# A change to a kernel

A Trainium2 kernel in raw Bass. Each change is traced through the code before it is run; then its result is given, and at the end why.

## The inputs

From the reference program:

~~~python
D_MODEL = 1024
BATCH = 1
SEQ = 512
DEPTH = 1
EPS = 1e-6
NEG = -1e30
A_HEADS = 8
A_KV_HEADS = 2
A_HEAD_DIM = 64
WINDOW = 128
BLOCK = 128
N_BUCKETS = 32
MAX_DISTANCE = 128
B_HEADS = 8
Q_LORA = 384
KV_LORA = 256
NOPE_DIM = 64
ROPE_DIM = 32
V_DIM = 64
ROPE_THETA = 10000.0
A_WIDTH = A_HEADS * A_HEAD_DIM
B_WIDTH = B_HEADS * V_DIM
MIX_WIDTH = A_WIDTH + B_WIDTH
IN_SPLITS = (A_WIDTH, A_KV_HEADS * A_HEAD_DIM, A_KV_HEADS * A_HEAD_DIM, Q_LORA, KV_LORA, ROPE_DIM)
IN_WIDTH = sum(IN_SPLITS)
N_EXPERTS = 16
EXPERT_FF = 1024
CAPACITY_FACTOR = 2
GRID_W = 64
CTX_LEN = 256
N_MIXERS = 2
A_HEADS_2 = 4
A_DK = 128
A_DV = 256
N_DIR = 2
CHUNK = 64
D_FF = 2816
A_PROJ = 2 * A_HEADS_2 * A_DK + A_HEADS_2 * A_DV + D_MODEL + 2 * N_DIR * A_HEADS_2
N_A = sum(1 for i in range(DEPTH) if i % N_MIXERS == 0)
N_B = DEPTH - N_A
_drawn_inputs = setup_inputs
def setup_inputs(seed=0):
    out = dict(first_inputs(seed))
    for name, value in second_inputs(seed + 1).items():
        if name != "x":
            out[name + "_2"] = value
    return out
def setup_inputs(seed=0):
    import zlib
    import numpy as np
    out = dict(_drawn_inputs(seed))
    spreads = {}
    factors = {'a_sink': 8.0,
     'b_mod_2': 3.183,
     'g_mix_2': 3.853,
     'g_ffn_2': 5.35,
     'a_head_gain_2': 8.0,
     'f_b_conv_2': 8.0}
    for name, (base, spread) in spreads.items():
        noise = np.random.default_rng([zlib.crc32(name.encode()), seed]).standard_normal(out[name].shape)
        drawn = base * np.exp(spread * noise) if base else spread * noise
        out[name] = __import__('jax').numpy.asarray(drawn.astype(out[name].dtype))
    for name, factor in factors.items():
        out[name] = (out[name] * factor).astype(out[name].dtype)
    return out
~~~

## The kernel

This version passes the check below. Parts that the changes do not touch are left out, as marked.

~~~python
from contextlib import ExitStack
import math
import numpy as np
import concourse.bass as bass
from concourse import mybir
F32 = mybir.dt.float32
F32R = mybir.dt.float32r
ALU = mybir.AluOpType
ACT = mybir.ActivationFunctionType
AX = mybir.AxisListType
P = 128
S = 512
D = 1024
NT = S // P
KD = D // P
HALF = 512
AH, AKV, AD = 8, 2, 64
CQ, CKV, ROPE, NOPE, VD = 384, 256, 32, 64, 64
BH, BW = 8, 96
# ... lines 20 to 22 left out
NEXP, CAP, PAIRS = 16, 64, 8
# ... lines 24 to 27 left out
CTXN = 256
NCT = CTXN // P
ALLN = CTXN + S
# ... lines 31 to 33 left out
SLOT = 2048
# ... lines 35 to 38 left out
XR = 24576
PERS = 28672
T16 = 33280
Z = 37376
QKV = 43136
SPARE = 51328
WORDS = 53190
SHARED = {
# ... lines 47 to 53 stand in the diff
    "dve_moe": "x_selcur x_onehot x_GT x_xe_d x_xT_d x_gcol x_act x_ye_d x_ylo x_add",
    "pe_mlstm": "pe_kr pe_rg pe_mb pe_Ms pe_St pe_Mo pe_yT pe_w2",
    "pe_ffn": "pe_hF pe_up pe_dn",
    "act_stats": "ssq1 rs1s sqBq sqBk st2s sqA sqG rO2 ssq2 rs2s ssq3 rs3s rsAs rsMs ssq4 rs4s ssq5 rs5s",
# ... lines 58 to 64 stand in the diff
    "pool_mlstm": "vone kp dmm qs yo",
    "pool_ffn": "hl gl_lo",
    "dve_stats": "rs1e rs1 stA stA_e stA_r stC_e stC_r st2r st2e st2i rO1 rO3 rs2e rs2 rs3e rs3 rsAe rsA rsMe rsM rs4e rs4 rs5h rs5e rs5",
    "dve_setup": "csil0 ones cols0 cols cols2 bvec qcols",
# ... lines 69 to 75 stand in the diff
    "pe_ctx": "pe_hcT pe_vc",
    "dve_proj": "xs hT hT_m hcT_m gsel0 gsel plo wg_lo gl gc gabs lf bc cc mm bm Gr Mn cn ql v_d mcol Rb",
# ... lines 78 to 90 left out
    def inc(self, name, key=0, by=1):
        shared = SEM_OF.get(name, name)
        self.count[shared] = self.count.get(shared, 0) + by
        self.here[name, key] = self.count[shared]
        return self.sem(name), by
    def at(self, name, key=0):
        return self.sem(name), self.value(name, key)
# ... lines 98 to 102 left out
def constants():
    ident = np.eye(P, dtype=np.float32)
    slot = np.tile(np.arange(1, CAP + 1, dtype=np.float32), (P, 1))
    slotc = (np.arange(P) % CAP + 1).astype(np.float32)[:, None]
    pos = np.arange(S, dtype=np.float32)
    freqs = (10000.0 ** (-np.arange(0, ROPE, 2, dtype=np.float32) / ROPE)).astype(np.float32)
    ang = (pos[:, None] * freqs[None, :]).astype(np.float32)
# ... lines 110 to 117 left out
    hot[bucket[inside], np.nonzero(inside)[0]] = 1.0
    outside = np.tile(np.where(inside, 0.0, NEG).astype(np.float32), (P, 1))
# ... lines 120 to 126 stand in the diff
    vc_dram = nc.dram_tensor("ctx_values_dram", (P, NCT * HALF), F32, kind="Internal").ap()
    bvec_dram = nc.dram_tensor("bias_rows_dram", (AH, P, S), F32, kind="Internal").ap()
    ctx = ExitStack()
    with ctx:
        M = Marks(nc, ctx, known)
        inc, at = M.inc, M.at
        base = -(-nc.sbuf_base // 32) * 32
        SB = ctx.enter_context(nc.sbuf_tensor("sb", [P, WORDS], F32))
# ... lines 135 to 142 left out
        CONV = place("conv", SPARE, 3 * S, F32)
        PS = ctx.enter_context(nc.psum_tensor("ps", [P, 8 * HALF], F32))
        def sb(off, *shape):
            n = int(np.prod(shape))
            v = SB[:, off:off + n]
            if len(shape) == 2:
                return v.rearrange("p (a b) -> p a b", a=shape[0])
            if len(shape) == 3:
                return v.rearrange("p (a b c) -> p a b c", a=shape[0], b=shape[1])
            return v
        def view(v, *shape):
            return v.rearrange("p (a b) -> p a b", a=shape[0])
        def bank(b, n=HALF):
            return PS[:, b * HALF:b * HALF + n]
# ... lines 157 to 161 left out
        ident, slot_row, slot_col, cosT, sinT = small(P), small(CAP), small(1), small(4, 16), small(4, 16)
        col1, col2 = small(P), small(P)
# ... lines 164 to 170 left out
        ssq, rs = small(16), small(16)
# ... lines 172 to 175 left out
        mc = small(2, 48)
        gs1, gs2, gsc = small(8), small(8), small(8)
        wr = small(KD, 16)
# ... lines 179 to 183 left out
        sm4 = small(8)
        aff = small(NT, 16)
        posT = small(NT, 16)
        tmp64 = small(NT, 16)
        max8 = small(2, 8)
# ... lines 189 to 191 left out
        MODROW = where[0]
        modrow = small(3, HALF)
        vrow = small(2, P)
        csil = small(KD, 32)
# ... lines 196 to 203 left out
        x_res = sb(XR, NT, D)
# ... lines 205 to 213 left out
        bias = sb(QKV + 4096, AH, 384)
# ... lines 215 to 218 left out
        oT_hi = [R_LOW[:, 8192 + k * S:8192 + (k + 1) * S] for k in range(4)] \
            + [place(f"r_oh{k}", o, S, F32R)[:, :] for k, o in enumerate((Z + 4096, Z + 4608, Z + 5120, SPARE))]
# ... lines 221 to 224 left out
        pB = [sb(o, S) for o in (SPARE, SPARE + S, SPARE + 2 * S, Z + 4096)]
# ... lines 226 to 228 left out
        qkT_hi, qkT_lo = ([[place(f"r_{part}{j}{h}", o + 1024 * n + 512 * j, S, F32R)[0:BW, :] for j in range(2)]
                           for h, o in enumerate((Z, Z + 2048, RING + 6 * SLOT, RING + 7 * SLOT))] for n, part in enumerate(("bh", "bl")))
# ... lines 231 to 233 left out
        rO = mxA[:, 0:8]
        h2 = sb(Z, NT, D)
# ... lines 236 to 241 stand in the diff
        SLOT_AT = [RING + SLOT * n for n in range(12)] + [T16, T16 + SLOT]
        RING_AT = SLOT_AT[10:14] + [MODROW, QKV + 6144] + SLOT_AT[0:10]
        ring = [sb(o, 2, D) for o in RING_AT]
        posr = place("r_posr", TABS, S, F32R)[0:16, :]
        selcur = place("r_selcur", SELCUR, P, F32R)[0:16, :]
        h2hi = [place(f"r_h2hi{t}", QKV + t * D, D, F32R) for t in range(NT)]
        h2lo = [place(f"r_h2lo{t}", Z + t * D, D, F32R) for t in range(NT)]
# ... lines 249 to 255 left out
        GT = place("r_gt", SPARE, S, F32R)
        sil = act = sb(SPARE + 512, S)
        onehot = view(place("r_onehot", SPARE + 1024, NT * P, F32R)[:, :], NT)
# ... lines 259 to 263 left out
        krc = sb(SPARE, NCT, MH * MDK)
        xc = [sb(SLOT_AT[6], D), sb(SLOT_AT[6] + D, D)]
        hcT = sb(SLOT_AT[7], KD, CTXN)
# ... lines 267 to 356 left out
        bank_of = {}
        EXPERT_ORDER = [("g", 0), ("u", 0), ("g", 1), ("u", 1), ("y", 0), ("y", 1)]
        @block.tensor
        def _(pe):
            owner = {}
            turn = [0]
            def claim(b, *freed_by):
                for m in owner.get(b, ()):
                    pe.wait_ge(*at(*m))
                owner[b] = freed_by
                return b
            def nb(key, *freed_by, banks=8):
                b = turn[0] % banks
                turn[0] += 1
                bank_of[key] = claim(b, *freed_by)
                return b
# ... lines 373 to 380 left out
            for t in range(NT):
                pe.wait_ge(*at(f"x_in{t}"))
                half, odd = divmod(t, 2)
                for k in range(KD):
# ... lines 385 to 387 left out
                    tr = pe.transpose(bank(b)[:, (k % 2) * 256 + odd * P:(k % 2) * 256 + (odd + 1) * P],
# ... lines 389 to 391 left out
            def keep_busy(b, count):
                for _ in range(count):
                    pe.matmul(bank(b), ident, x_res[:, 0, 0:HALF], start=True, stop=True)
# ... lines 395 to 425 left out
            for j in range(10):
                freed = ("qT_" + "da"[j % 2], j) if j < 4 else ("kz", 3) if j == 4 else ("cT", j - 5)
                b = nb(("T", j), freed)
                for t in range(NT):
# ... lines 430 to 434 left out
                    tr = pe.transpose(bank(b)[:, t * P:(t + 1) * P], src, ident)
# ... lines 436 to 451 left out
            def mod_half(m):
                k, half = divmod(m, 2)
                pe.wait_ge(*at(f"w_mod{m % 5}", m))
                for j2 in range(6):
                    r, j = divmod(6 * half + j2, 4)
                    mm = pe.matmul(PS[32 * j:32 * j + 32, (5 + r) * HALF:(6 + r) * HALF], csil[:, k, :],
                                   w_mod[m % 5][:, j2 * HALF:(j2 + 1) * HALF], start=(k == 0), stop=(k == KD - 1),
                                   skip_group_check=True)
# ... lines 460 to 465 left out
            for b in range(8):
# ... lines 467 to 473 left out
                for i in range(4):
                    x = nb(("At", b, i), ("ptA_" + "da"[i % 2], (b, i)), banks=5)
                    pe.wait_ge(*at("Ap", (b, i)))
                    for kk in range(nk):
                        tr = pe.transpose(bank(x)[:, kk * P:(kk + 1) * P], pA[:, 4 * (b % 2) + i, kk * P:(kk + 1) * P], ident)
# ... lines 479 to 508 left out
            def turn_mod():
                for r in range(3):
                    x = fixed(5 + r, ("mc", r), ("mc", r))
                    pe.wait_ge(*at("modrow", r))
                    for q in range(4):
                        tr = pe.transpose(bank(x)[:, q * P:(q + 1) * P], modrow[:, r, q * P:(q + 1) * P], ident)
# ... lines 515 to 518 left out
            def b_heads(h):
                for j, src in enumerate((qb, kb)):
                    x = fixed(5 + j, ("bT", h, j), (("ql_b", "kl_b")[j], h))
                    for t in range(NT):
                        tr = pe.transpose(PS[0:BW, x * HALF + t * P:x * HALF + (t + 1) * P], src[:, t, h * BW:(h + 1) * BW], ident)
                    tr.then_inc(*inc("pe_bT", (h, j)))
            def first_heads():
# ... lines 526 to 528 left out
                for t in range(NT):
# ... lines 530 to 532 left out
                    for h in range(2):
                        for j, src in enumerate((qb, kb)):
                            x = bank_of["bT", h, j]
                            tr = pe.transpose(PS[0:BW, x * HALF + t * P:x * HALF + (t + 1) * P], src[:, t, h * BW:(h + 1) * BW], ident)
# ... lines 537 to 547 left out
            def b_values(g):
                x = fixed(7, ("Bo", g), ("oTb", g))
                for kk in range(NT):
                    for e in range(2):
# ... lines 552 to 554 left out
                        mm = pe.matmul(PS[64 * e:64 * e + 64, x * HALF:x * HALF + 256], vb[:, kk, h * VD:(h + 1) * VD],
                                       pT[g % 2][e][:, kk, :], start=(kk == 0), stop=(kk == NT - 1), skip_group_check=True)
# ... lines 557 to 569 left out
            for u in range(32):
# ... lines 571 to 574 left out
                for kk in range(NT):
                    tr = pe.transpose(bank(x)[:, kk * P:(kk + 1) * P], pB[u % 4][:, kk * P:(kk + 1) * P], ident)
                tr.then_inc(*inc("pe_Bt", u))
                if u == 24:
                    turn_mod()
                if u % 8 in (0, 3) and u < 24:
                    b_heads(u // 8 * 2 + u % 8 // 3 + 2)
# ... lines 582 to 589 stand in the diff
                        if t == 0 and hf == 0:
                            pe.wait_ge(*at("wol", k))
                            pe.wait_ge(*at("oTl", k))
# ... lines 593 to 602 stand in the diff
                        o = k % 2 * CTXN + tt * P
                        tr = pe.transpose(bank(x)[:, o:o + P], xc[tt][:, k * P:(k + 1) * P], ident)
                    if k % 2:
                        tr.then_inc(*inc("pe_hcT", k // 2))
            def turn_affinities():
                x2 = nb("affT", ("affT", 0), banks=7)
                pe.wait_ge(*at("aff"))
# ... lines 610 to 619 stand in the diff
                        mm = pe.matmul(bank(bank_of["vc", tt]), hcT[:, k, tt * P:(tt + 1) * P], w_vc[:, k, :],
                                       start=(k == 0), stop=(k == KD - 1))
                        if k == KD // 2 - 1 and tt == NCT - 1:
# ... lines 623 to 665 stand in the diff
            tr.then_inc(*inc("pe_posT"))
            def gather(i):
                pe.wait_ge(*at("x_onehot", i))
                for hf in range(2):
                    claim(6 + hf, ("x_xe_" + "da"[hf], i))
                    for t in range(NT):
                        if i == 0:
                            pe.wait_ge(*at("h2hi", t))
                            pe.wait_ge(*at("h2lo", t))
                        for part in (h2hi, h2lo):
                            mm = pe.matmul(bank(6 + hf), onehot[:, t, :], part[t][:, hf * HALF:(hf + 1) * HALF],
                                           start=(t == 0 and part is h2hi), stop=(t == NT - 1 and part is h2lo))
                    mm.then_inc(*inc("x_pe_xe", (i, hf)))
                claim(5, ("x_gcol", i))
                for t in range(NT):
                    mm = pe.matmul(bank(5, 16), onehot[:, t, :].bitcast(F32), aff[:, t, :], start=(t == 0), stop=(t == NT - 1))
                mm.then_inc(*inc("x_pe_g", i))
            def turn_xe(i):
                pe.wait_ge(*at("x_xe_d", i))
                pe.wait_ge(*at("x_xe_a", i))
                for j in range(2):
                    claim(6 + j, ("x_xT_" + "da"[j], i))
                    for q in range(4):
                        tr = pe.transpose(bank(6 + j)[:, q * P:(q + 1) * P], xe[:, 512 * j + q:512 * (j + 1):4], ident)
                    tr.then_inc(*inc("x_pe_xT", (i, j)))
            def turn_act(i, e):
                claim(3, ("x_aT", (i, e)))
                pe.wait_ge(*at("x_act", (i, e)))
                for fb in range(4):
                    tr = pe.transpose(bank(3)[:, fb * P:(fb + 1) * P], act[:, fb:512:4], ident)
# ... lines 696 to 769 left out
            for t in range(NT):
# ... lines 771 to 774 left out
                for k in range(KD):
                    x = nb(("hT", k), ("hT_a" if k in T_ACT else "hT", k)) if t == 0 else bank_of["hT", k]
                    tr = pe.transpose(bank(x)[:, t * P:(t + 1) * P], xn[:, t, k * P:(k + 1) * P], ident)
                    if t == NT - 1:
                        tr.then_inc(*inc("pe_hT", k))
            def first_keys():
# ... lines 781 to 789 left out
                for k in range(KD):
                    pe.wait_ge(*at(("hT_l", "hT_m")[k % 2], k))
                    for h in range(2):
                        mm = pe.matmul(bank(bank_of["kl", h]), w_h[:, k, h * P:(h + 1) * P], hT_lo[k], start=False, stop=(k == KD - 1),
                                       skip_group_check=True)
# ... lines 795 to 814 left out
            def m_turn_keys(h):
                x = nb(("kr", h), ("kr", h))
                pe.wait_ge(*at("kl", h))
                for n in range(NT):
                    tr = pe.transpose(bank(x)[:, n * P:(n + 1) * P], kTm[:, h, n * P:(n + 1) * P], ident)
                tr.then_inc(*inc("pe_kr", h))
            def m_columns():
# ... lines 822 to 825 left out
                for n, rows in enumerate(blocks):
                    tr = pe.transpose(bank(x)[:, n * 36:(n + 1) * 36], rows, ident[0:36, 0:36])
# ... lines 828 to 1051 left out
        def _(eng):
            act_ = nc.scalar.activation
            def copy(o, i_, scale=1.0, bias=0.0):
                return act_(o, i_, ACT.Identity, bias=bias, scale=scale)
            v1 = vrow[:, 0, :]
            eng.wait_ge(*at("vrow0"))
            def rows(dst, r, name, n):
                eng.dma_start(dst[r:r + n, :], I[name].rearrange("a (r c) -> (a r) c", c=P)).then_inc(*inc("vec1_in", "last", 16))
# ... lines 1060 to 1069 left out
            def x_turned(half, ks):
                for k in ks:
                    eng.wait_ge(*at("pe_xT", (half, k | 1)))
                    copy(xT_hi[k][:, half * 256:(half + 1) * 256], bank(4 * half + k // 2)[:, (k % 2) * 256:(k % 2 + 1) * 256],
                         scale=col1[:, C_LN1 + k:C_LN1 + k + 1]).then_inc(*inc("xT_h", (half, k)))
# ... lines 1075 to 1134 left out
            for n in range(4):
                g, e = divmod(n, 2)
                copy(kz[64 * e:64 * e + 64, g, :], bank(bank_of["T", 4])[64 * g:64 * g + 64, :],
                     scale=col2[64 * g:64 * g + 64, C_AK:C_AK + 1]).then_inc(*inc("kz", n))
# ... lines 1139 to 1155 left out
            for b in range(8):
# ... lines 1157 to 1170 left out
                for e in range(2):
                    a = copy(oT[:, 2 * g + e, n * P:(n + 1) * P], bank(bank_of["Ao", b])[:, e * P:(e + 1) * P],
                             scale=col1[:, C_OA + 2 * g + e:C_OA + 2 * g + e + 1])
# ... lines 1174 to 1210 left out
            def b_out(g):
# ... lines 1212 to 1216 left out
                copy(oT[:, 4 + g // 2, g % 2 * 256:(g % 2 + 1) * 256], bank(bank_of["Bo", g], 256),
                     scale=col1[:, C_OB + g // 2:C_OB + g // 2 + 1]).then_inc(*inc("oTb", g))
# ... lines 1219 to 1227 left out
            for r in range(3):
                eng.wait_ge(*at("pe_mod", 15))
# ... lines 1230 to 1251 left out
            for k in range(4, KD):
                wo_round(k)
# ... lines 1254 to 1283 stand in the diff
                        if tt:
                            eng.wait_ge(*at("ssqc", tt - 1))
                        act_(sb(SLOT_AT[7], D), xc[tt], ACT.Square, accum_out=ssq[:, 12 + tt:13 + tt]).then_inc(*inc("ssqc", tt))
                if t == 1:
# ... lines 1288 to 1298 stand in the diff
            def x_rows(i):
# ... lines 1300 to 1304 left out
            def y_rows(i, e):
                eng.wait_ge(*at("x_used", 24 * i + 16 + 4 * e + 3))
                b = 1 + e
                copy(ye[64 * e:64 * e + 64, 0:HALF], PS[0:64, b * HALF:(b + 1) * HALF]).then_inc(*inc("x_ye_a", (i, e)))
# ... lines 1309 to 1536 left out
            for q, (kind, j) in enumerate(PIECES):
# ... lines 1538 to 1541 left out
                for f in (2 * j, 2 * j + 1) if kind == "up" else ():
# ... lines 1543 to 1547 left out
                    copy(conv[:, f % 3, :], bank(bank_of["gate", f]), scale=col2[:, C_CONV + NF + f:C_CONV + NF + f + 1],
                         bias=col2[:, C_BCONV + f:C_BCONV + f + 1]).then_inc(*inc("cv1", f))
# ... lines 1550 to 1567 left out
        def _(eng):
# ... lines 1569 to 1799 left out
            mean_eps(rO[:, 4:8], bank(7, 4), HALF).then_inc(*inc("rO1", 1))
# ... lines 1801 to 1815 stand in the diff
                o = x_res[:, t, hf * HALF:(hf + 1) * HALF]
                if part:
                    eng.wait_ge(*at("x1", (t, 0, hf)))
                eng.wait_ge(*at("pe_wo", (t, part, hf)))
                ve.scalar_tensor_tensor(o, bank(bank_of["wo", t, part, hf]), rO[:, 4 * part + t:4 * part + t + 1], o,
                                        ALU.mult, ALU.add).then_inc(*inc("x1", (t, part, hf)))
# ... lines 1822 to 1824 left out
            for t in range(NT):
                c = slice(4 + t, 5 + t)
                if t == 1:
                    eng.wait_ge(*at("ssqc", NCT - 1))
                    mean_eps(rs[:, 12:14], ssq[:, 12:14], D).then_inc(*inc("rsce"))
                for hf in range(2):
                    x1_add(t, 1, hf)
# ... lines 1832 to 1858 stand in the diff
            ve.reciprocal(sm4[:, 4:8], sm4[:, 4:8]).then_inc(*inc("lgr"))
            eng.wait_ge(*at("lgr"))
            ve.tensor_tensor(aff, tmp64, sm4[:, 4:8].unsqueeze(2).broadcast_to([P, NT, 16]), ALU.mult).then_inc(*inc("aff"))
            h2_rest(3)
            eng.wait_ge(*at("affT"))
            for r in range(CAP // 8):
                if r:
                    eng.wait_ge(*at("topk", 2 * r - 1))
                ve.max(max8[0:16, r % 2, :], work).then_inc(*inc("topk", 2 * r))
                eng.wait_ge(*at("topk", 2 * r))
                ve.match_replace(work, max8[0:16, r % 2, :], work, -1.0).then_inc(*inc("topk", 2 * r + 1))
            eng.wait_ge(*at("topk", 2 * (CAP // 8) - 1))
            ve.tensor_scalar(sel, work, 0.0, None, ALU.is_lt).then_inc(*inc("sel"))
            eng.wait_ge(*at("sel"))
            ve.tensor_tensor_scan(scan16, ones[0:16, 0:1].broadcast_to([16, S]), sel, 0.0, ALU.mult, ALU.add).then_inc(*inc("slots"))
            eng.wait_ge(*at("slots"))
            ve.tensor_tensor(posr, scan16, sel, ALU.mult).then_inc(*inc("pos"))
            eng.wait_ge(*at("pe_posT"))
            ve.tensor_copy(posT, bank(bank_of["posT"], 64).rearrange("p (t e) -> p t e", t=NT)).then_inc(*inc("posT"))
            eng.wait_ge(*at("posT"))
            def choose(i):
# ... lines 1880 to 1882 left out
                for e in range(2):
                    a = ve.tensor_tensor(onehot[:, :, e * CAP:(e + 1) * CAP],
                                         posT[:, :, 2 * i + e:2 * i + e + 1].broadcast_to([P, NT, CAP]),
# ... lines 1886 to 2014 left out
                ve.tensor_tensor_scan(TM, CC, CC, 0.0, ALU.max, ALU.max).then_inc(*inc("mm"))
# ... lines 2016 to 2221 left out
            for q, (kind, j) in enumerate(PIECES):
# ... lines 2223 to 2235 left out
                if (kind, j) in (("down", 2), ("down", 5)):
# ... lines 2237 to 2239 left out
                    for t in range(NT):
                        for hf in range(2):
                            eng.wait_ge(*at("pe_dn", (j, t, hf)))
                            gated_add(bank(bank_of["dn", group, t, hf]), 1, t, hf, "x3", (group, t, hf)).then_inc(*inc("x3", (group, t, hf)))
                            if group and hf == 0:
                                o = x_res[:, t, 0:HALF]
                                eng.wait_ge(*at("ssq5", (t, 0)))
                                mean_eps(rs[:, 8 + t:9 + t], ssq[:, 8 + t:9 + t], D).then_inc(*inc("rs5h", t))
                                ve.tensor_tensor(o, o, gfin[:, 0:HALF], ALU.mult).then_inc(*inc("xg", t))
                        if group:
                            c, o = slice(8 + t, 9 + t), x_res[:, t, HALF:D]
                            eng.wait_ge(*at("rs5h", t))
                            eng.wait_ge(*at("ssq5", (t, 1)))
                            ve.scalar_tensor_tensor(rs[:, c], ssq[:, 12 + t:13 + t], 1.0 / D, rs[:, c], ALU.mult, ALU.add).then_inc(*inc("rs5e", t))
                            eng.wait_ge(*at("rs5s", t))
                            ve.reciprocal(rs[:, c], rs[:, c]).then_inc(*inc("rs5", t))
                            eng.wait_ge(*at("rs5", t))
                            ve.scalar_tensor_tensor(o, o, rs[:, c], gfin[:, HALF:D], ALU.mult, ALU.mult).then_inc(*inc("fin", t))
        @block.gpsimd
        def _(eng):
            eng.memset(vrow.rearrange("p a b -> p (a b)"), 1.0).then_inc(*inc("vrow0"))
            eng.wait_ge(*at("vrow0"))
            v2 = vrow[:, 1, :]
            def rows(dst, r, name, n):
                eng.dma_start(dst[r:r + n, :], I[name].rearrange("a (r c) -> (a r) c", c=P)).then_inc(*inc("vec_in", "last", 16))
# ... lines 2265 to 2270 stand in the diff
            eng.dma_start(v2[C_BQN:C_BQN + 1, 0:64], I["b_qn_g"]).then_inc(*inc("vec_in", "last", 16))
            eng.dma_start(v2[C_BKN:C_BKN + 1, 0:64], I["b_kn_g"]).then_inc(*inc("vec_in", "last", 16))
            for q in range(4):
                eng.dma_start(v2[C_BG:C_BG + 1, 32 * q:32 * q + 4], I["a_b_gate_2"][:, 4 * q:4 * q + 4]).then_inc(*inc("vec_in", "last", 16))
# ... lines 2275 to 2280 stand in the diff
            for r, j4, i in GATE_AT:
                row = modrow[32 * j4:32 * j4 + 1, r, :]
                a = eng.tensor_tensor(row, row, bmrow[32 * j4:32 * j4 + 1, r - 1, :], ALU.add)
            a.then_inc(*inc("gate_row"))
            eng.wait_ge(*at("hcT", KD - 1))
            eng.dma_start(hc_dram, hcT.rearrange("p k q -> p (k q)")).then_inc(*inc("hc_out", 0, 16))
# ... lines 2287 to 2290 left out
            eng.tensor_tensor(p_lo(0), p_raw(0), p_hi(0).bitcast(F32), ALU.subtract).then_inc(*inc("plo0"))
            for k in range(0, KD, 2):
                eng.wait_ge(*at("hT_h", k))
                eng.tensor_tensor(hT_lo[k], hT_x[k], hT_hi[k].bitcast(F32), ALU.subtract).then_inc(*inc("hT_l", k))
            for k in range(0, KD, 2):
                eng.wait_ge(*at("hcT_h", k))
                eng.tensor_tensor(hcT_lo[k], hcT_x[k], hcT_hi[k].bitcast(F32), ALU.subtract).then_inc(*inc("hcT_l", k))
# ... lines 2298 to 2301 left out
            def m_scaled_keys(h):
                if h >= 2:
                    eng.wait_ge(*at("pe_St", (h - 2, 1, 3)))
                for d in range(2):
                    eng.tensor_tensor(kp[h % 2][:, d, 0:NCT, :], krc[:, :, h * MDK:(h + 1) * MDK],
                                      acol[:, 0:NCT, d, h:h + 1].broadcast_to([P, NCT, MDK]), ALU.mult)
                    eng.tensor_tensor(kp[h % 2][:, d, NCT:5, :], kr[:, h, d:d + 3, :],
                                      acol[:, NCT + d:5 + d, d, h:h + 1].broadcast_to([P, 3, MDK]), ALU.mult).then_inc(*inc("kp", (h, d)))
# ... lines 2310 to 2336 left out
            for a in range(2):
                cols = slice(256 * a, 256 * a + 256)
                for k in range(0, KD, 2):
                    eng.wait_ge(*at("hh", (a, k)))
                    eng.tensor_tensor(hF_lo[k][:, cols], hF_x[k][:, cols], hF_hi[k][:, cols].bitcast(F32), ALU.subtract).then_inc(*inc("hl", (a, k)))
            for f in range(NF):
                eng.wait_ge(*at("gh", f))
                eng.tensor_tensor(g_lo(f), conv[:, f % 3, :], g_hi(f).bitcast(F32), ALU.subtract).then_inc(*inc("gl_lo", f))
        @block.sync
        def _(sp):
            sp.dma_start(SB[:, PERS:PERS + P + CAP + 1 + 128], I["const_a"]).then_inc(*inc("const_in", 0, 16))
            xv = I["x"].rearrange("a (t p) d -> p (a t) d", p=P)
            for t in range(NT):
                sp.dma_start(x_res[:, t, :], xv[:, t, :]).then_inc(*inc(f"x_in{t}", 0, 16))
# ... lines 2351 to 2358 left out
            sp.dma_start(bias, bass.AP(bvec_dram.tensor, P - 1, [[S - 1, P], [P * S, AH], [1, 384]])).then_inc(*inc("bias_in", 0, 16))
            wm = I["w_mod_2"].rearrange("a (k p) n -> p (a k) n", p=P)
            sp.wait_ge(*at("pe_z", (3, 2)))
            for m in range(16):
                if m == 14:
                    sp.dma_start(w_qb, I["w_qb"].rearrange("a (k p) n -> p (a k) n", p=P)).then_inc(*inc("w_qb", 0, 16))
                    sp.dma_start(w_kvb, I["w_kvb"].rearrange("a (k p) n -> p (a k) n", p=P)).then_inc(*inc("w_kvb", 0, 16))
                    sp.dma_start(wr, I["w_router"].rearrange("a (k p) n -> p (a k) n", p=P)).then_inc(*inc("wr_in", 0, 16))
                if m >= 5:
                    sp.wait_ge(*at("pe_mod", m - 5))
                sp.dma_start(w_mod[m % 5], wm[:, m // 2, (m % 2) * 3072:(m % 2 + 1) * 3072]).then_inc(*inc(f"w_mod{m % 5}", m, 16))
# ... lines 2370 to 2385 stand in the diff
            sp.dma_start(g2row, I["ln2_g"].broadcast_to([P, D])).then_inc(*inc("g2_in", 0, 16))
# ... lines 2387 to 2407 stand in the diff
            expert_load(6)
            sp.wait_ge(*at("hc_out"))
            sp.wait_ge(*at("vc_out"))
            expert_load(12)
            for c in range(RINGN, NCHUNK, 2):
                expert_load(c)
# ... lines 2414 to 2480 left out
~~~

## The check

Each version is built for the chip and then run in the instruction-level simulator with its race detector on. The run must end, and the outputs must be finite and agree with the reference within bounds. A version can fail by a data race, a semaphore race, a deadlock, NaN or inf, wrong values, a read of memory that it has not written, or a refusal by the build. The simulator fills memory that was never written with NaN and refuses most reads of bytes that still belong to an earlier tile.

## Change 1, to the kernel above

~~~diff
--- before.py
+++ after.py
@@ -47,7 +47,7 @@
     "pe_front": "pe_ln1 pe_vec pe_bvec pe_vec2 pe_xT pe_z pe_T",
     "pe_window": "pe_As pe_At pe_Ao pe_mod",
     "pe_latent": "pe_qb pe_kv pe_mc pe_bT pe_Bs pe_Bt pe_Bo pe_on",
-    "pe_route": "pe_wo pe_h2T pe_lg pe_affT pe_posT",
+    "pe_route": "pe_wo pe_h2T pe_lp pe_lg pe_affT pe_posT",
     "pe_proj": "pe_hT pe_pgl pe_pgc pe_gl pe_gc pe_kl pe_kc pe_ql pe_v pe_mcol pe_o",
     "pe_moe": "x_pe_posb x_pe_g x_pe_xe x_pe_xT x_pe_aT x_pe_sc x_used",
     "act_moe": "x_sil x_aT x_xe_a x_xT_a x_ye_a x_yhi",
@@ -58,7 +58,7 @@
     "act_front": "warm csil xT_h wi_h z_a zsqA zsqC stA_s stC_s zc qT_a kz",
     "act_window": "Ae Aes ptA_a oTa modrow",
     "act_latent": "woh oTh qb_a kv_a kr_ready qh kh Be ptB oTb",
-    "act_router": "h2T_a h2hi lge affT",
+    "act_router": "h2T_a lpe h2hi lge affT",
     "act_proj": "xn_a hT_a gpl gpc hT_h hcT_h phi wg_hi gexp gln kl kc v_a kr acol floor osig",
     "act_mlstm": "cnh gb bb D C0 yf ym yn_a yT_h w2hi",
     "act_ffn": "cv1 cs gh whi hh fin_a",
@@ -69,7 +69,7 @@
     "dve_front": "xT_l wi_l z_d zqk qT_d cT",
     "dve_window": "As negA esA0 Aden Arec Ap ptA_d sumA",
     "dve_latent": "wol oTl qb_d kv_d kr0 krr_t krr qkn qrr_t qk mc gcols sumG ql_b kl_b negB Brec Bp",
-    "dve_router": "x1 rs2h h2 h2T_d h2lo lgx lgm lgs lgr aff topk sel slots pos posT",
+    "dve_router": "lsel x1 rs2h h2 h2T_d h2lo lgw lgx lgm lgs lgr aff topk sel slots pos posT",
     "pool_proj": "plo0 hT_l hcT_l g0",
     "dve_ctx": "rsce rsc",
     "act_ctx": "ssqc rscs xc hcT vc",
@@ -120,7 +120,7 @@
     return np.ascontiguousarray(np.concatenate([ident, slot, slotc, *rot], axis=1)), \
         np.ascontiguousarray(np.concatenate([hot, outside], axis=1))
 C_LN1, C_CQ, C_CKV, C_OA, C_OB, C_GMIX, C_GFFN, C_BMOD, C_C, C_CC = 0, 8, 11, 13, 17, 21, 29, 37, 85, 93
-C_CONV, C_BCONV, C_HG, C_AQ, C_AK, C_BQN, C_BKN, C_BG = 0, 66, 88, 96, 97, 98, 99, 100
+C_CONV, C_BCONV, C_HG, C_AQ, C_AK, C_BQN, C_BKN, C_BG, C_LN2 = 0, 66, 88, 96, 97, 98, 99, 100, 101
 def program(nc, I, out, known):
     gate_dram = nc.dram_tensor("gate_rows_dram", (2, D), F32, kind="Internal").ap()
     hc_dram = nc.dram_tensor("ctx_cols_dram", (P, KD * CTXN), F32, kind="Internal").ap()
@@ -236,6 +236,9 @@
         h2T = sb(QKV + 4096, 2, KD, P)
         g2row = sb(QKV + 6144, D)
         junk2 = sb(SPARE + 512, D)
+        lpart = [sb(SPARE + 1536 + P * i, P) for i in range(2)]
+        lsel = max8.rearrange("p a b -> p (a b)")
+        wr_g = csil
         rows16 = sb(Z + 4096, 2, S)
         scan16, work = rows16[0:16, 0, :], rows16[0:16, 1, :]
         sel = sb(SPARE, S)[0:16, :]
@@ -582,8 +585,8 @@
                 if u % 4 == 1 and u > 4:
                     b_values(u // 4 - 1)
             b_values(7)
-            def out_product(t, part):
-                for hf in range(2):
+            def out_product(t, part, hfs=(0, 1)):
+                for hf in hfs:
                     x = nb(("wo", t, part, hf), ("x1", (t, part, hf)), banks=7)
                     tok, col = slice(t * P, (t + 1) * P), slice(hf * HALF, (hf + 1) * HALF)
                     for k in range(4 * part, 4 * part + 4):
@@ -593,10 +596,10 @@
                         mm = split_product(bank(x), oT_hi[k][:, tok], oT_lo[k][:, tok], wo_hi[:, k, col], wo_lo[:, k, col],
                                            k == 4 * part, k == 4 * part + 3)
                     mm.then_inc(*inc("pe_wo", (t, part, hf)))
-            def turn_context():
+            def turn_context(ks):
                 for tt in range(NCT):
                     pe.wait_ge(*at("xc", tt))
-                for k in range(KD):
+                for k in ks:
                     if k % 2 == 0:
                         x = nb(("hcT", k // 2), ("hcT", k + 1), banks=7)
                     for tt in range(NCT):
@@ -610,10 +613,10 @@
                 for t in range(NT):
                     tr = pe.transpose(PS[0:16, x2 * HALF + t * P:x2 * HALF + (t + 1) * P], aff[:, t, :], ident)
                 tr.then_inc(*inc("pe_affT"))
-            def context_values(ks):
+            def context_values():
                 pe.wait_ge(*at("w_vc"))
-                pe.wait_ge(*at("hcT", KD - 1))
-                for k in ks:
+                for k in range(KD):
+                    pe.wait_ge(*at("hcT", k))
                     for tt in range(NCT):
                         if k == 0:
                             nb(("vc", tt), ("vc", tt), banks=7)
@@ -623,43 +626,59 @@
                             mm.then_inc(*inc("pe_vc", "half"))
                         if k == KD - 1:
                             mm.then_inc(*inc("pe_vc", tt))
-                        if k == 1 and tt == 0:
-                            turn_affinities()
-            def turn_h2(t):
-                for kh in range(2):
-                    x = nb(("h2T", t, kh), ("h2T_" + "da"[kh], t), banks=7)
-                    pe.wait_ge(*at("h2", (t, kh)))
+            def turn_rows(t, khs=(0, 1)):
+                for kh in khs:
+                    x = nb(("h2T", t, kh), ("h2T_" + "ad"[kh], t), banks=7)
+                    pe.wait_ge(*at("x1", (t, 1, kh)))
                     for k in range(4):
-                        tr = pe.transpose(bank(x)[:, k * P:(k + 1) * P], h2[:, t, (4 * kh + k) * P:(4 * kh + k + 1) * P], ident)
+                        tr = pe.transpose(bank(x)[:, k * P:(k + 1) * P], x_res[:, t, (4 * kh + k) * P:(4 * kh + k + 1) * P], ident)
                     tr.then_inc(*inc("pe_h2T", (t, kh)))
-            def logits(t):
+            def logit_parts(t):
                 pe.wait_ge(*at("h2T_d", t))
                 pe.wait_ge(*at("h2T_a", t))
+                if t >= 2:
+                    pe.wait_ge(*at("lpe", t - 2))
+                o = 7 * HALF + t % 2 * P
                 for k in range(KD):
-                    mm = pe.matmul(PS[:, 7 * HALF + 16 * t:7 * HALF + 16 * (t + 1)], h2T[:, t % 2, k, :], wr[:, k, :],
-                                   start=(k == 0), stop=(k == KD - 1))
-                mm.then_inc(*inc("pe_lg", t))
-            pe.wait_ge(*at("wr_in"))
+                    j = k % 4
+                    mm = pe.matmul(PS[32 * j:32 * j + 32, o:o + P], wr_g[:, k, :], h2T[:, t % 2, k, :],
+                                   start=(k < 4), stop=(k >= 4), skip_group_check=True)
+                mm.then_inc(*inc("pe_lp", t))
+            def logit_sums(t):
+                pe.wait_ge(*at("lpe", t))
+                o = 7 * HALF + 256 + 16 * t
+                pe.matmul(PS[:, o:o + 16], lpart[t % 2], lsel, start=True, stop=True).then_inc(*inc("pe_lg", t))
+            pe.wait_ge(*at("wr_g"))
             for t in range(NT):
                 out_product(t, 0)
                 if t == 0:
                     out_squares(1)
-            claim(7, ("lgm", 0))
-            for t in range(NT):
-                if t == NT - 1:
-                    turn_context()
-                out_product(t, 1)
-                if t:
-                    turn_h2(t - 1)
-                if t > 1:
-                    logits(t - 2)
-            context_values(range(1))
-            turn_h2(3)
-            logits(2)
-            logits(3)
-            context_values(range(1, KD))
+            claim(7, ("lgw", 0))
+            pe.wait_ge(*at("lsel"))
+            out_product(0, 1)
+            out_product(1, 1)
+            turn_rows(0)
+            out_product(2, 1)
+            turn_rows(1)
+            logit_parts(0)
+            out_product(3, 1, (0,))
+            turn_rows(2)
+            logit_parts(1)
+            logit_sums(0)
+            out_product(3, 1, (1,))
+            logit_parts(2)
+            logit_sums(1)
+            turn_rows(3)
+            logit_sums(2)
+            turn_context(range(4))
+            logit_parts(3)
+            turn_context((4, 5))
+            logit_sums(3)
+            turn_context((6, 7))
+            turn_affinities()
+            context_values()
             x = nb("posT", ("posT", 0), banks=7)
-            keep_busy(x, 1)
+            keep_busy(x, 3)
             pe.wait_ge(*at("pos"))
             for t in range(NT):
                 tr = pe.transpose(bank(x)[:, t * 16:(t + 1) * 16], posr.bitcast(F32)[:, t * P:(t + 1) * P], ident[0:16, 0:16])
@@ -1254,30 +1273,47 @@
                 o_round(k)
             eng.wait_ge(*at("rO1", 1))
             act_(rO, rO, ACT.Sqrt).then_inc(*inc("rO2"))
-            def h2_evac(t):
-                eng.wait_ge(*at("pe_h2T", (t, 1)))
+            def rows_evac(t):
+                eng.wait_ge(*at("pe_h2T", (t, 0)))
+                if t >= 2:
+                    eng.wait_ge(*at("pe_lp", t - 2))
+                copy(h2T[:, t % 2, 0:4, :], bank(bank_of["h2T", t, 0]).rearrange("p (k q) -> p k q", k=4)).then_inc(*inc("h2T_a", t))
+            def parts_evac(t):
+                eng.wait_ge(*at("pe_lp", t))
                 if t >= 2:
                     eng.wait_ge(*at("pe_lg", t - 2))
-                copy(h2T[:, t % 2, 4:8, :], bank(bank_of["h2T", t, 1]).rearrange("p (k q) -> p k q", k=4)).then_inc(*inc("h2T_a", t))
+                o = t % 2 * P
+                copy(lpart[t % 2], bank(7)[:, o:o + P]).then_inc(*inc("lpe", t))
+            def h2_round(t):
+                eng.wait_ge(*at("h2", (t, 1)))
                 copy(h2hi[t][:, :], h2[:, t, :]).then_inc(*inc("h2hi", t))
+            def context_cols(ks):
+                for k in ks:
+                    eng.wait_ge(*at("pe_hcT", k // 2))
+                    o = k % 2 * CTXN
+                    act_(hcT[:, k, :], bank(bank_of["hcT", k // 2])[:, o:o + CTXN], ACT.Identity, scale=gsc[:, k:k + 1],
+                         bias=mc[:, 1, k:k + 1]).then_inc(*inc("hcT", k))
             for t in range(NT):
-                if t == NT - 1:
-                    for k in range(KD):
-                        eng.wait_ge(*at("pe_hcT", k // 2))
-                        o = k % 2 * CTXN
-                        act_(hcT[:, k, :], bank(bank_of["hcT", k // 2])[:, o:o + CTXN], ACT.Identity, scale=gsc[:, k:k + 1],
-                             bias=mc[:, 1, k:k + 1]).then_inc(*inc("hcT", k))
                 if t == 1:
                     eng.wait_ge(*at("rsce"))
                     act_(rs[:, 12:14], rs[:, 12:14], ACT.Sqrt).then_inc(*inc("rscs"))
                 for hf in range(2):
+                    if t == NT - 1 and hf:
+                        rows_evac(2)
+                        parts_evac(1)
+                        h2_round(2)
+                        parts_evac(2)
                     eng.wait_ge(*at("x1", (t, 1, hf)))
                     act_(junk2[:, hf * HALF:(hf + 1) * HALF], x_res[:, t, hf * HALF:(hf + 1) * HALF], ACT.Square,
                          accum_out=ssq[:, 4 + 2 * t + hf:5 + 2 * t + hf]).then_inc(*inc("ssq2", (t, hf)))
+                if t:
+                    rows_evac((0, 1, 3)[t - 1])
                 eng.wait_ge(*at("rs2e", t))
                 act_(rs[:, 4 + t:5 + t], rs[:, 4 + t:5 + t], ACT.Sqrt).then_inc(*inc("rs2s", t))
-                if t:
-                    h2_evac(t - 1)
+                if t > 1:
+                    parts_evac((0, 3)[t - 2])
+                if t in (1, 2):
+                    h2_round(t - 1)
                 if t == 0:
                     eng.wait_ge(*at("xc_in"))
                     for tt in range(NCT):
@@ -1288,11 +1324,12 @@
                     eng.wait_ge(*at("rsc"))
                     for tt in range(NCT):
                         copy(xc[tt], xc[tt], scale=rs[:, 12 + tt:13 + tt]).then_inc(*inc("xc", tt))
-            h2_evac(3)
             eng.wait_ge(*at("lgm"))
             act_(tmp64, tmp64, ACT.Exp).then_inc(*inc("lge"))
+            h2_round(3)
             eng.wait_ge(*at("pe_affT"))
             copy(work, PS[0:16, bank_of["affT"] * HALF:(bank_of["affT"] + 1) * HALF]).then_inc(*inc("affT"))
+            context_cols(range(KD))
             for tt in range(NCT):
                 eng.wait_ge(*at("pe_vc", tt))
                 copy(vc[:, tt, :], bank(bank_of["vc", tt])).then_inc(*inc("vc", tt))
@@ -1801,15 +1838,15 @@
             eng.wait_ge(*at("rO2"))
             ve.reciprocal(rO, rO).then_inc(*inc("rO3"))
             eng.wait_ge(*at("rO3"))
+            ve.tensor_reduce(lsel, ident.rearrange("p (j c) -> p c j", j=4)[:, 0:16, :], AX.X, ALU.add).then_inc(*inc("lsel"))
             eng.wait_ge(*at("x_again"))
             eng.wait_ge(*at("g2_in"))
-            def h2_evac(t):
-                eng.wait_ge(*at("pe_h2T", (t, 0)))
+            def rows_evac(t):
+                eng.wait_ge(*at("pe_h2T", (t, 1)))
                 if t >= 2:
-                    eng.wait_ge(*at("pe_lg", t - 2))
-                ve.tensor_copy(h2T[:, t % 2, 0:4, :], bank(bank_of["h2T", t, 0]).rearrange("p (k q) -> p k q", k=4)).then_inc(*inc("h2T_d", t))
+                    eng.wait_ge(*at("pe_lp", t - 2))
+                ve.tensor_copy(h2T[:, t % 2, 4:8, :], bank(bank_of["h2T", t, 1]).rearrange("p (k q) -> p k q", k=4)).then_inc(*inc("h2T_d", t))
             def h2_rest(t):
-                eng.wait_ge(*at("pe_h2T", (t, 1)))
                 eng.wait_ge(*at("h2hi", t))
                 ve.tensor_tensor(h2lo[t][:, :], h2[:, t, :], h2hi[t][:, :].bitcast(F32), ALU.subtract).then_inc(*inc("h2lo", t))
             def x1_add(t, part, hf):
@@ -1832,27 +1869,34 @@
                     if hf == 0:
                         eng.wait_ge(*at("ssq2", (t, 0)))
                         mean_eps(rs[:, c], ssq[:, 4 + 2 * t:5 + 2 * t], D).then_inc(*inc("rs2h", t))
+                        if t == NT - 1:
+                            rows_evac(2)
+                            h2_rest(2)
+                if t in (1, 2):
+                    rows_evac(t - 1)
                 if t == 1:
                     eng.wait_ge(*at("rscs"))
                     ve.reciprocal(rs[:, 12:14], rs[:, 12:14]).then_inc(*inc("rsc"))
                 eng.wait_ge(*at("rs2h", t))
                 eng.wait_ge(*at("ssq2", (t, 1)))
                 ve.scalar_tensor_tensor(rs[:, c], ssq[:, 5 + 2 * t:6 + 2 * t], 1.0 / D, rs[:, c], ALU.mult, ALU.add).then_inc(*inc("rs2e", t))
+                if t == NT - 1:
+                    rows_evac(3)
                 eng.wait_ge(*at("rs2s", t))
                 ve.reciprocal(rs[:, c], rs[:, c]).then_inc(*inc("rs2", t))
                 eng.wait_ge(*at("rs2", t))
                 for hf in range(2):
                     s_ = slice(hf * HALF, (hf + 1) * HALF)
                     ve.scalar_tensor_tensor(h2[:, t, s_], x_res[:, t, s_], rs[:, c], g2row[:, s_], ALU.mult, ALU.mult).then_inc(*inc("h2", (t, hf)))
-                if t:
-                    h2_evac(t - 1)
+                if t in (1, 2):
                     h2_rest(t - 1)
-            h2_evac(3)
             eng.wait_ge(*at("pe_lg", 3))
-            lgt = bank(7, 64).rearrange("p (t e) -> p t e", t=NT)
-            ve.tensor_reduce(sm4[:, 0:4], lgt, AX.X, ALU.max).then_inc(*inc("lgx"))
+            lgt = bank(7)[:, 256:320].rearrange("p (t e) -> p t e", t=NT)
+            ve.tensor_tensor(tmp64, lgt, rs[:, 4:8].unsqueeze(2).broadcast_to([P, NT, 16]), ALU.mult).then_inc(*inc("lgw"))
+            eng.wait_ge(*at("lgw"))
+            ve.tensor_reduce(sm4[:, 0:4], tmp64, AX.X, ALU.max).then_inc(*inc("lgx"))
             eng.wait_ge(*at("lgx"))
-            ve.tensor_tensor(tmp64, lgt, sm4[:, 0:4].unsqueeze(2).broadcast_to([P, NT, 16]), ALU.subtract).then_inc(*inc("lgm"))
+            ve.tensor_tensor(tmp64, tmp64, sm4[:, 0:4].unsqueeze(2).broadcast_to([P, NT, 16]), ALU.subtract).then_inc(*inc("lgm"))
             eng.wait_ge(*at("lge"))
             ve.tensor_reduce(sm4[:, 4:8], tmp64, AX.X, ALU.add).then_inc(*inc("lgs"))
             eng.wait_ge(*at("lgs"))
@@ -2265,6 +2309,7 @@
             eng.dma_start(v2[C_CONV:C_CONV + 66, :], I["f_w_conv_2"].rearrange("a k (r c) -> (a k r) c", c=P)).then_inc(*inc("vec_in", "last", 16))
             rows(v2, C_BCONV, "f_b_conv_2", NF)
             rows(v2, C_HG, "a_head_gain_2", 8)
+            rows(v2, C_LN2, "ln2_g", 8)
             for r, name in ((C_AQ, "a_q_norm_g"), (C_AK, "a_k_norm_g")):
                 for e in range(2):
                     eng.dma_start(v2[r:r + 1, 64 * e:64 * e + 64], I[name]).then_inc(*inc("vec_in", "last", 16))
@@ -2275,6 +2320,11 @@
             eng.dma_start(gq.rearrange("p a b -> p (a b)"), I["b_qr_g"].broadcast_to([P, ROPE])).then_inc(*inc("rope_in", 0, 16))
             eng.dma_start(gk.rearrange("p a b -> p (a b)"), I["b_kr_g"].broadcast_to([P, ROPE])).then_inc(*inc("rope_in", 0, 16))
             eng.dma_start(sink, I["a_sink"].broadcast_to([P, AH])).then_inc(*inc("rope_in", 0, 16))
+            eng.wait_ge(*at("wr_in"))
+            eng.wait_ge(*at("cols2"))
+            eng.wait_ge(*at("pe_mod", 15))
+            eng.tensor_tensor(wr_g[:, :, 0:16], wr, col2[:, C_LN2:C_LN2 + 8].unsqueeze(2).broadcast_to([P, KD, 16]), ALU.mult).then_inc(*inc("wr_g"))
+            eng.wait_ge(*at("wr_g"))
             eng.wait_ge(*at("modrow", 2))
             eng.wait_ge(*at("pe_mc", 2))
             eng.wait_ge(*at("bmod_in"))
@@ -2370,16 +2420,16 @@
             sp.wait_ge(*at("pe_mod", 14))
             sp.dma_start(w_o, I["w_o"].rearrange("a (k p) n -> p (a k) n", p=P)).then_inc(*inc("w_o", 0, 16))
             experts = [I[n].rearrange("a e (c p j) f -> (a e) c p (j f)", p=P, j=4) for n in ("w_gate", "w_up", "w_down")]
-            def expert_load(c):
+            def expert_load(c, halves=None):
                 kind, e = EXPERT_ORDER[c % 24 // 4]
                 s = c % RINGN
                 rows = experts["guy".index(kind)][c // 24 * 2 + e, c % 4 // 2]
                 if c >= RINGN:
                     sp.wait_ge(*at("x_used", c + 1 - RINGN))
-                if RING_AT[s + 1] == RING_AT[s] + SLOT:
+                if halves is None and RING_AT[s + 1] == RING_AT[s] + SLOT:
                     sp.dma_start(sb(RING_AT[s], 2 * SLOT), rows).then_inc(*inc(f"w_slot{s // 2}", c, 16))
                 else:
-                    for i in range(2):
+                    for i in halves or (0, 1):
                         sp.dma_start(sb(RING_AT[s + i], SLOT), rows[:, i * SLOT:(i + 1) * SLOT]).then_inc(*inc(f"w_slot{s // 2}", c, 16))
             sp.wait_ge(*at("pe_Bo", 7))
             sp.dma_start(x_res, xv).then_inc(*inc("x_again", 0, 16))
@@ -2387,21 +2437,25 @@
             for r, j4, i in GATE_AT:
                 sp.dma_start(bmrow[32 * j4:32 * j4 + 1, r - 1, :], I["b_mod_2"][:, (4 * r + j4) * HALF:(4 * r + j4 + 1) * HALF]).then_inc(*inc("bmod_in", 0, 16))
             sp.wait_ge(*at("pe_on", 1))
+            expert_load(10, (1,))
             for t in range(NCT):
                 sp.dma_start(xc[t], I["ctx_2"][0, t * P:(t + 1) * P, :]).then_inc(*inc("xc_in", 0, 16))
             aw = I["a_w_in_2"].rearrange("a (k p) n -> p (a k) n", p=P)
             sp.wait_ge(*at("pe_wo", (3, 0, 1)))
             sp.dma_start(w_vc, aw[:, :, 1024:1024 + HALF]).then_inc(*inc("w_vc", 0, 16))
             sp.dma_start(wg, I["a_w_in_2"].rearrange("a (k p) n -> p (a k) n", p=P)[:, :, 3072:3088]).then_inc(*inc("wg_in", 0, 16))
-            for c in (14, 10):
-                expert_load(c)
+            expert_load(14)
+            expert_load(10, (0,))
+            expert_load(2, (0,))
             sp.wait_ge(*at("gate_row"))
             for r, j4, i in GATE_AT:
                 sp.dma_start(gate_dram[i // 2:i // 2 + 1, (i % 2) * HALF:(i % 2 + 1) * HALF], modrow[32 * j4:32 * j4 + 1, r, :]).then_inc(*inc("gate_out", 0, 16))
             sp.wait_ge(*at("pe_wo", (3, 1, 1)))
-            for c in (0, 2, 8):
-                expert_load(c)
+            expert_load(0)
+            expert_load(2, (1,))
+            expert_load(8)
             sp.wait_ge(*at("gate_out"))
+            sp.wait_ge(*at("pe_lp", NT - 1))
             sp.wait_ge(*at("h2", (NT - 1, 1)))
             expert_load(4)
             sp.wait_ge(*at("pe_vc", NCT - 1))
~~~

### Trace

1. Hunks in order.
- SHARED: adds pe_lp, lpe, lsel, lgw to shared semaphores; wr_g is not listed, so `SEM_OF.get(name, name)` gives it its own.
- C_LN2 = 101: eight new rows of v2, columns of col2.
- New views: lpart at SPARE+1536 and +1664, lsel over max8, wr_g over csil.
- PE: transposes x_res instead of h2; logit_parts and logit_sums in bank 7; new order; keep_busy 3.
- ScalarE: rows_evac, parts_evac, h2_round, context_cols moved late.
- VectorE: lsel, rows_evac for kh=1, h2_rest loses its pe_h2T wait, logits scaled by rs.
- GpSimd: loads ln2_g, writes wr_g.
- Sync: expert loads split into halves and moved; waits pe_lp 3 before `expert_load(4)`.

2. Arithmetic. wr_g[p,k,e] = wr times ln2_g[128k+p]; rows 101..108 fit in 128. Chunks k and k+4 accumulate in quadrant j. lsel[p,c] = sum over j of ident[p,32j+c], so logit_sums adds the four quadrants for c<16. Rows with c>=16 hold products with the old csil columns 16..31, which mod_half already read whole, times zero. The rs scale follows in lgw, after all rs2. The values match the old logits.

3. wr_g over csil. The write waits `at("pe_mod", 15)`, the last reader mod_half, and PE waits `at("wr_g")`. Whether cols2 covers column 101 depends on lines left out. max8 is rewritten by topk after affT, which follows logit_sums(3) through pe_lg, lgw and aff.

4. Written-bits in bank 7. In logit_parts k=0..3 start in four different quadrants, k=4..7 add, with no other start between. logit_sums clears bits, not data, and a later parts group starts afresh. The sums are sound.

5. Bank 7, two engines. The Trainium skill, "PSUM — Partial Sum Buffer", states that two engines on one bank and quadrant collide even at disjoint columns, so guarding goes by bank. Is parts_evac's read of bank 7 ordered against PE writes into bank 7? PE order: logit_parts(0), out_product(3,1,(0,)), turn_rows(2), logit_parts(1), logit_sums(0). parts_evac(0) reads columns 0..127 on all partitions after `at("pe_lp", 0)`. logit_parts(1) writes columns 128..255 and waits h2T_d 1, h2T_a 1, and lpe only `if t >= 2`. ScalarE at t=2 runs rows_evac(1), the rs2s Sqrt, then parts_evac(0). So h2T_a 1 precedes lpe 0 on the shared act_router count, and waiting for it does not cover lpe 0.

6. Does another wait of PE close it? Count the `nb(..., banks=7)` calls from a base n: part 0 takes 8, plus whatever out_squares takes. Then wo(0,1) a0,a1; wo(1,1) a2,a3; h2T0 a4,a5; wo(2,1) a6,a7; h2T1 a8,a9; wo(3,1,0) a10; h2T2 a11,a12. Each claim waits the owner seven back: a10 waits x1(1,1,1), a11 waits h2T_a 0, a12 waits h2T_d 0. turn_rows(2) waits x1(2,1,0) and x1(2,1,1). h2T_d 1 is rows_evac(1) on VectorE at t=2, after ssq2(2,0) and x1_add(2,1,1). All of these precede parts_evac(0) or are independent of it. No printed wait orders logit_parts(1) after lpe 0, nor parts_evac(0) after pe_lp 1. A PE write and a ScalarE read of bank 7, same quadrants, stand unordered.

7. The pattern on later trips. parts_evac(1) waits pe_lp 1 only; logit_sums(0) follows logit_parts(1) directly on PE, waits lpe 0, and writes columns 256..271 of bank 7. parts_evac(1) comes at t=3 after ssq2(3,0) and rows_evac(2). rows_evac(2) waits pe_h2T(2,0) and pe_lp 0, both before logit_sums(0). So this read and that write are unordered too. logit_parts(2) waits lpe 0 and h2T_a 2, which precedes lpe 1: unordered against parts_evac(1), and both follow rows_evac(2) closely. parts_evac(2) waits pe_lg 0 and pe_lp 2, while logit_sums(1) writes straight after logit_parts(2), having lpe 1 already: that overlap is near certain in time. parts_evac(3) waits pe_lp 3, after logit_sums(2), and logit_sums(3) waits lpe 3; that trip is closed. The bytes are disjoint in every case, so the conflict is one of bank only.

8. Byte-level order in bank 7. Reuse of columns t%2 waits lpe t-2; lpart reuse waits pe_lg t-2; lgw waits pe_lg 3. The rO1 read of `bank(7, 4)` precedes rO3, then lsel, which PE waits before logit_parts(0). Closed by those waits.

9. Deadlock walk. ScalarE t=2: rows_evac(1) needs turn_rows(1), whose claims wait x1(0,1,1) and x1(1,1,0): met. parts_evac(0) needs pe_lp 0, needing h2T_a 0 and h2T_d 0 from t=1: met. At t=3 VectorE runs x1_add(3,1,0), rs2h, rows_evac(2), h2_rest(2), which waits h2hi 2. ScalarE reaches h2_round(2) after parts_evac(1), needing pe_lp 1: met. parts_evac(2) needs pe_lp 2, after out_product(3,1,(1,)) at a13 (owner a6, x1(2,1,0)) and h2T_d 2: met. turn_rows(3) a14,a15 wait x1(2,1,1) and h2T_a 1.

10. Context banks. turn_context takes a16..a19 (owners h2T_d 1, x1(3,1,0), h2T_a 2, h2T_d 2); affT a20 waits x1(3,1,1); vc a21,a22 wait h2T_a 3, h2T_d 3; posT a23 waits hcT 1, which context_cols gives after affT. The chain pe_lg 3, lgw, lgm, lge, aff, pe_affT, affT, hcT has no back edge. No cycle appears.

11. h2_rest without pe_h2T. h2lo overwrites h2 in place; PE no longer reads h2, and the other reader, h2_round, is covered by `at("h2hi", t)`. h2_round waits h2(t,1), after h2(t,0) on VectorE's FIFO queue.

12. lpart at SPARE+1536..1791 is 52864..53119, under WORDS 53190, just past junk2 and onehot, which end at SPARE+1535. pB[2] also ends at 1535. oT_hi and sel lie at SPARE..+511. No overlap among printed views.

13. Expert loads. RING_AT has 16 entries. c=4 uses MODROW and QKV+6144. MODROW holds modrow 1536, vrow 256 and csil 256 words, together one SLOT of 2048, so it overwrites wr_g; the new `at("pe_lp", NT - 1)` covers the last read. c=10 uses SLOT_AT[4] and [5], c=2 uses T16 and T16+SLOT. Each split still adds 16 twice, and here[name, c] keeps 32, as the two-DMA branch did. w_slot5 and w_slot1 now get 32 where the joined load gave 16; the counting is automatic. What lay in SLOT_AT[5] until pe_on 1, and in T16 until pe_wo(3,0,1), is defined in lines left out.

14. h2T buffers: both rows_evac wait pe_lp t-2. h2hi[t] spans QKV..QKV+4095, below h2T at QKV+4096. x_res is read by PE after x1(t,1,kh), its last write in this phase.

15. Weighing. Values, written-bits, waits and space hold up. What remains is steps 5 to 7: ScalarE reads of bank 7 unordered against PE writes into the same bank and quadrants, first parts_evac(0) against logit_parts(1), and more tightly parts_evac(2) against logit_sums(1). The columns are disjoint, so a byte-only check would let it through, but the bank rule counts it as a conflict. The forecast is a PSUM bank conflict in bank 7.

Verdict before the run: it fails with a data race (chance of passing: 35 in 100).

### Result

The version failed with a data race.

~~~text
PsumBankConflict: PSUM bank conflict (core 0): PE WRITE(ps) and the earlier Activation READ(ps) both use PSUM bank 7, partitions 0-31, and nothing orders them: the earlier instruction is Activation instruction #328 and engine PE is only synchronized with Activation instructions through #326.
Prior Instruction I-8231 : ACT Activation wait:S[pe_route]>=19 out=[dt.float32@sb_set+52864:[[53190, 128], [1, 128]]] in=[dt.float32@ps_set+3584:[[4096, 128], [1, 128]], 0, 1, 0] func=ActivationFunctionType.Identity  update:S[act_router]++1
Current Instruction I-1922 :  PE Matmult wait:S[act_router]>=3 out=[dt.float32@ps_set+3712:[[4096, 32], [1, 128]]] in=[dt.float32@sb_set+48256:[[53190, 128], [1, 128]], dt.float32@sb_set+32880:[[53190, 128], [1, 32]]] start_tensor_calc=True stop_tensor_calc=False tile_size=(128, 32) tile_position=(0, 0) 
~~~

## Trying a fix

Steps 5 and 6 found it: Activation #328 is `parts_evac(0)`, reading from 3584; the PE matmul writing from 3712 is `logit_parts(1)`, synchronized through #326. Step 7's pairs share the fault. Issuing each `logit_sums(t - 1)` before `logit_parts(t)` orders both directions; waiting for `lpe` in `logit_parts` alone would not.

~~~diff
--- before.py
+++ after.py
@@ -664,9 +664,9 @@
             out_product(3, 1, (0,))
             turn_rows(2)
+            logit_sums(0)
             logit_parts(1)
-            logit_sums(0)
             out_product(3, 1, (1,))
+            logit_sums(1)
             logit_parts(2)
-            logit_sums(1)
             turn_rows(3)
             logit_sums(2)
~~~

`logit_sums(t - 1)` waits for `lpe` t-1, so both it and `logit_parts(t)` follow the previous read. `parts_evac(t)` waits for `pe_lp` t, now behind those sums. `lpe` 0 and 1 depend only on PE work already issued, so no cycle appears, and `pe_route` counts follow the new order. The main risk is a hidden fault in the early expert loads, whose earlier readers are partly in left-out lines. Chance of passing: 77 in 100.

The patched version passed the check.

The pass confirms that the new order of the two pairs leaves bank 7 guarded in both directions; the patched version was not run on a chip. The patch cures the fault. It gives up the overlap of `logit_parts(1)` and `logit_parts(2)` with the preceding `parts_evac`. The wait for `lpe` t-2 in `logit_parts` is redundant, as it already was before the patch. The printed lines show no other place to mend, since `logit_sums(2)` already preceded `logit_parts(3)`.

## Why change 1 failed

The rule comes from the Trainium skill, "PSUM — Partial Sum Buffer": two engines on one bank and 32-partition quadrant collide even at disjoint columns. Before the change, `logits` alone wrote bank 7 in this phase, and VectorE read it only after `pe_lg` 3, so no read fell between the writes. By the same page an overlap on a chip raises PSUM_COLLISION and mostly gives the reader wrong data.

The trace in hindsight. Step 5 decided it, naming the pair and why h2T_a 1 does not cover lpe 0; step 6 found no other printed wait, though its base count left `out_squares` open.

The result settles step 15's doubt: the check goes by bank and quadrant, not by bytes. The failing run stopped before step 7's further pairs, such as `parts_evac(2)` against `logit_sums(1)`; the patched version orders them too. Steps 3 and 13 rested on left-out lines; the patched version leaves the `wr_g` write and the expert loads as they were, and it passes in the simulator.

To carry over. When matmul outputs are double-buffered by column inside one PSUM bank, check that each TensorE write is ordered, before or after, against every ScalarE or VectorE read of that bank and quadrant, not only against the read of the same columns.
